# A change to a kernel

A Trainium2 kernel in raw Bass. Each change is traced through the code before it is run; then its result is given, and at the end why.

## The inputs

From the reference program:

~~~python
D_MODEL = 1024
BATCH = 1
SEQ = 512
DEPTH = 2
DEC_BATCH = 8
DEC_SEQ = 4
PAST_LEN = 2048
PAGE_SIZE = 128
N_HEADS = 8
N_KV_HEADS = 2
HEAD_DIM = D_MODEL // N_HEADS
KV_GROUP = N_HEADS // N_KV_HEADS
ROT_DIM = HEAD_DIM // 4
IDX_HEADS = 8
IDX_DIM = 64
IDX_ROT = IDX_DIM // 4
TOPK_MAX = 256
CONV_CH = D_MODEL
CONV_W = 3
D_FF = 4 * D_MODEL
N_META = 16
ROPE_THETA = 500000.0
QBLK = 128
LN_EPS = 1e-5
ALPHA = (2 * DEPTH) ** 0.25
BETA = (8 * DEPTH) ** -0.25
Q_W = N_HEADS * HEAD_DIM
KV_W = N_KV_HEADS * HEAD_DIM
IQ_W = IDX_HEADS * IDX_DIM
SPLITS = (Q_W, KV_W, KV_W, IQ_W, IDX_DIM, IDX_HEADS, CONV_CH, CONV_CH, CONV_CH, D_MODEL, D_MODEL)
P_TOTAL = Q_W + 2 * KV_W + IQ_W + IDX_DIM + IDX_HEADS + 3 * CONV_CH + 2 * D_MODEL
kernel_name = 'dsa_shortconv_gated_hybrid_step'
_drawn_inputs = setup_inputs
def setup_inputs(seed: int = 0) -> dict:
    key = jax.random.key(seed)
    ks = jax.random.split(key, 24)
    n_pages = PAST_LEN // PAGE_SIZE
    n_pool = (DEC_BATCH * n_pages * 5) // 4
    f32 = jnp.float32
    nrm = lambda k, s: jax.random.normal(k, s, f32)
    perm = jax.random.permutation(ks[0], n_pool)[:DEC_BATCH * n_pages]
    return {
        'x_prompt': nrm(ks[1], (BATCH, SEQ, D_MODEL)),
        'x_sample': nrm(ks[2], (DEC_BATCH, DEC_SEQ, D_MODEL)),
        'cache_k': nrm(ks[3], (DEPTH, n_pool, PAGE_SIZE, N_KV_HEADS, HEAD_DIM)),
        'cache_v': nrm(ks[4], (DEPTH, n_pool, PAGE_SIZE, N_KV_HEADS, HEAD_DIM)),
        'cache_idx_k': nrm(ks[5], (DEPTH, n_pool, PAGE_SIZE, IDX_DIM)),
        'state_conv': nrm(ks[6], (DEPTH, DEC_BATCH, CONV_W - 1, CONV_CH)),
        'page_table': perm.reshape(DEC_BATCH, n_pages).astype(jnp.int32),
        'meta_tokens': nrm(ks[7], (N_META, D_MODEL)),
        'w_in': nrm(ks[8], (DEPTH, D_MODEL, P_TOTAL)) * D_MODEL ** -0.5,
        'conv_w': nrm(ks[9], (DEPTH, CONV_W, CONV_CH)) * CONV_W ** -0.5,
        'w_attn_out': nrm(ks[10], (DEPTH, Q_W, D_MODEL)) * Q_W ** -0.5,
        'w_conv_out': nrm(ks[11], (DEPTH, CONV_CH, D_MODEL)) * CONV_CH ** -0.5,
        'w_o': nrm(ks[12], (DEPTH, D_MODEL, D_MODEL)) * (D_MODEL ** -0.5 * BETA),
        'ln1_g': 1.0 + 0.02 * nrm(ks[13], (DEPTH, D_MODEL)),
        'ln1_b': 0.02 * nrm(ks[14], (DEPTH, D_MODEL)),
        'w_up': nrm(ks[15], (DEPTH, D_MODEL, D_FF)) * D_MODEL ** -0.5,
        'w_down': nrm(ks[16], (DEPTH, D_FF, D_MODEL)) * (D_FF ** -0.5 * BETA),
        'ln2_g': 1.0 + 0.02 * nrm(ks[17], (DEPTH, D_MODEL)),
        'ln2_b': 0.02 * nrm(ks[18], (DEPTH, D_MODEL)),
    }
def setup_inputs(seed=0):
    import zlib
    import numpy as np
    out = dict(_drawn_inputs(seed))
    spreads = {}
    factors = {}
    for name, (base, spread) in spreads.items():
        noise = np.random.default_rng([zlib.crc32(name.encode()), seed]).standard_normal(out[name].shape)
        drawn = base * np.exp(spread * noise) if base else spread * noise
        out[name] = __import__('jax').numpy.asarray(drawn.astype(out[name].dtype))
    for name, factor in factors.items():
        out[name] = (out[name] * factor).astype(out[name].dtype)
    return out
~~~

## The kernel

This version passes the check below. Parts that the changes do not touch are left out, as marked.

~~~python
from contextlib import ExitStack, contextmanager
import concourse.bass as bass
from concourse import mybir
F32 = mybir.dt.float32
F32R = mybir.dt.float32r
BF16 = mybir.dt.bfloat16
I32 = mybir.dt.int32
U32 = mybir.dt.uint32
ACT = mybir.ActivationFunctionType
ALU = mybir.AluOpType
AX_X = mybir.AxisListType.X
P = 128
DM = 1024
KC = DM // P
DEPTH = 2
SEQ, N_META = 512, 16
RP = SEQ + N_META
NB, NS = 8, 4
RS = NB * NS
R = RP + RS
RH = R // 2
HEADS, KVH, HD = 8, 2, 128
GRP = HEADS // KVH
IH, ID = 8, 64
ROT, IDX_ROT = HD // 4, ID // 4
HEAD_LINKS = 16
KV_W = KVH * HD
PAST, PAGE = 2048, 128
NPG = PAST // PAGE
TPP = PAST // P
KEYS_S = PAST + RS
# ... lines 32 to 47 left out
TILES = [(0, 128), (128, 128), (256, 128), (384, 128), (512, 16), (528, 32)]
PTILES = TILES[:5]
KW = [min(c + 128, RP) for c, _ in PTILES]
USES = (73, 72)
SLOT_USES = (62, 62, 6, 5, 5, 5)
PAIR_USES = 60
READY, HIDDEN = 56, 38
QH, GA, GATES, CONV, GB, AO, WO, MLP = -1, 0, 1, 4, 5, 6, 7, 8
P1_SLOT, P1_SLOT_USE = (2, 3, 4, 5, 0, 1, 2, 4, 5), (0, 0, 0, 0, 0, 0, 1, 1, 1)
ORDER = (4, 0, 1, 2, 3)
def phase_use(s, ph):
    return (9, 8)[s] + 4 * ph
def slot_use(ph):
    return 5 + 4 * ph
def gate_use(k, hh, i):
    n = 3 * hh + k
    return n % 2, i * 3 + (phase_use(n % 2, GATES) + n // 2)
def gate_slot_use(k, hh, i):
    return i * 3 + (slot_use(GATES) + (3 * hh + k) // 2)
JOBS = ([(0, 0), (0, 1), (0, 4), (0, 2), (0, 3)] + [(c, r) for c in (1, 2, 3) for r in range(4)]
# ... lines 68 to 73 stand in the diff
    return 512 * (j % 2)
# ... lines 75 to 80 stand in the diff
    eng.sem_inc(started, 1)
class Chain:
    def __init__(self, eng, sem, started):
        self.eng, self.sem, self.started, self.base, self.k = eng, sem, started, 0, 0
    def link(self, ins, alone=False):
        ins.then_inc(self.sem, 1)
        self.k += 1
        self.eng.wait_ge(self.sem, self.base + self.k)
        if alone:
            apart(self.eng, self.started)
    def wait(self, behind=0):
# ... lines 92 to 105 left out
def trunk_program(nc, a):
    with ExitStack() as ctx:
        def sb(name, shape, dt):
            return ctx.enter_context(nc.sbuf_tensor(name, shape, dt))
# ... lines 110 to 113 left out
        def at(name, shape, dt, off):
            return nc.alloc_sbuf_tensor_at(name, shape, dt, offset=off)
        BIG = KC * R * 4
        X = sb("X", [P, KC, R], F32)
        off_axh, off_axl, off_ahh, off_ahl = (arena(n, BIG) for n in ("r_axh", "r_axl", "r_ahh", "r_ahl"))
        AXh, AXl = at("AXh", [P, KC, R], F32R, off_axh), at("AXl", [P, KC, R], F32R, off_axl)
        AHh, AHl = at("AHh", [P, KC, R], F32R, off_ahh), at("AHl", [P, KC, R], F32R, off_ahl)
        KVB = [[at(f"KVB{s}{b4}", [P, 4, KV_W], F32, o + 4096 * b4) for b4 in range(4)]
               for s, o in enumerate((off_ahh, off_ahl + 1536))]
        assert off_ahl == off_ahh + BIG
# ... lines 124 to 130 stand in the diff
        RSTD = at("RSTD", [P, R], F32, off_q + 4 * R)
        XS, SS = at("XS", [P, R], F32, off_q + 8 * R), at("SS", [P, R], F32, off_q + 12 * R)
        off_sg = arena("r_sg", BIG)
# ... lines 134 to 140 stand in the diff
        for r in range(1, 5):
            TK.append(at(f"TK{r}", [P, KW[r]], F32, o))
            o += 4 * KW[r]
# ... lines 144 to 152 stand in the diff
        QCOS, QSIN = at("QCOS", [32, R], F32, off_u + 4480), at("QSIN", [32, R], F32, off_u + 6720)
        KI, KD = at("KI", [P, R], F32, off_u + 8960), at("KD", [P, R], F32, off_u + 11200)
        KDl = at("KDl", [P, R], F32R, off_u + 11200)
        QS = at("QS", [P, NB, IH, NS], F32, off_u + 13440)
        PP = [at(f"PP{i}", [P, RP], F32, off_u + 4576 + 2112 * i) for i in range(2)]
        PPT = [at(f"PPT{i}", [P, 512], F32, off_u + 8800 + 2048 * i) for i in range(2)]
        QT = at("QT", [P, KVH, GRP * 16], F32, off_u + 12896)
        BLK = at("BLK", [P, P], F32, off_u + 13408)
        bs = at("bs", [P, 16], F32, off_u + 13920)
        MS = at("MS", [RS, KEYS_S], BF16, off_u)
        QP = at("QP", [P, NB, KVH, HEADS, NS], F32, off_u + 4160)
        KTR = [at(f"KTR{i}", [P, 512], F32, off_u + 6208 + 2048 * i) for i in range(4)]
        MT = [at(f"MT{i}", [P, R], F32, off_u + 2240 * i) for i in range(4)]
        NAT = [at(f"NAT{i}", [P, DM], F32, off_u + 4096 * i) for i in range(2)]
        ST = [sb(f"ST{s}", [P, KC, P], F32) for s in range(2)]
        WH = [sb(f"WH{s}", [P, KC, P], F32R) for s in range(2)]
# ... lines 169 to 172 left out
        KT = sb("KT", [P, KVH, R], F32)
        VN = sb("VN", [P, 6, KV_W], F32)
        off_m = arena("r_m", 2 * sum(KW[1:]) + 4 * KEYS_S)
        MP, o = [None], off_m
        for r in range(1, 5):
            MP.append(at(f"MP{r}", [P, KW[r]], BF16, o))
            o += 2 * KW[r]
        TKX, ZK = at("TKX", [P, 544], F32, o), at("ZK", [P, 544], F32, o + 2176)
        JK = at("JK", [P, 544], BF16, o + 4352)
        PS_S = at("PS_S", [P, KEYS_S], F32, off_m)
        O_S = at("O_S", [P, KV_W], F32, off_m + 8320)
# ... lines 184 to 190 stand in the diff
        WKN = at("WKN", [P, 6, ID + IH], F32, off_w)
        CSN = at("CSN", [P, 2, P], F32, off_w)
        ident = sb("ident", [P, P], F32)
        identb = sb("identb", [P, P], BF16)
        repb = sb("repb", [16, GRP * 16], BF16)
# ... lines 196 to 214 left out
        eps, one = sb("eps", [P, 1], F32), sb("one", [P, 1], F32)
        PS = [ctx.enter_context(nc.psum_tensor(f"PS{s}", [P, 2, 512], F32)) for s in range(2)]
        PB = ctx.enter_context(nc.psum_tensor("PB", [P, 4, 512], F32))
        HALF = [PS[i // 2][:, i % 2, 0:RH] for i in range(4)]
        def k_bank(t):
# ... lines 220 to 225 stand in the diff
            return PS[t % 2] if t < 4 else PB[:, 2 * (t - 4):2 * (t - 4) + 2, :]
        def x_rows(t, hb):
            return x_banks(t)[:, hb, :].rearrange("p (c r) -> p c r", r=P)[:, :, 0:XT[t][1]]
        def sem(name):
            return ctx.enter_context(nc.semaphore(name))
        loaded = [sem(f"loaded{s}") for s in range(2)]
        hi_done = [sem(f"hi_done{s}") for s in range(2)]
        lo_done = [sem(f"lo_done{s}") for s in range(2)]
        mm_done = [sem(f"mm_done{s}") for s in range(6)]
        half_mm, half_ea, half_ed, v1_ev = sem("half_mm"), sem("half_ea"), sem("half_ed"), sem("v1_ev")
        hid_ready = sem("hid_ready")
        evac_done = [sem(f"evac_done{s}") for s in range(2)]
        started = sem("started")
        a_ready = sem("a_ready")
        dve_own = sem("dve_own")
# ... lines 241 to 244 left out
        ki_ready, kv_ready, q_ready = sem("ki_ready"), sem("kv_ready"), sem("q_ready")
        qi_split = sem("qi_split")
        ki_t, ki_e, wi_mm, wib_ready = sem("ki_t"), sem("ki_e"), sem("wi_mm"), sem("wib_ready")
        kv_t, kv_e = sem("kv_t"), sem("kv_e")
        out_small = sem("out_small")
        out_k, out_v = [sem(f"out_k{i}") for i in range(2)], sem("out_v")
        sc_mm, sc_relu, sc_acc = sem("sc_mm"), sem("sc_relu"), sem("sc_acc")
        kit_t, kit_e, ss_step, ss_mm, ss_relu = (sem("kit_t"), sem("kit_e"), sem("ss_step"), sem("ss_mm"),
                                                 sem("ss_relu"))
# ... lines 254 to 256 left out
        inv_done = sem("inv_done")
# ... lines 258 to 284 left out
        def _(sp):
            def load(s, n, src):
                sp.wait_ge(lo_done[s], n + 1)
# ... lines 288 to 306 left out
            for l in range(DEPTH):
                def use(s, n):
                    return l * USES[s] + n
# ... lines 310 to 350 left out
        def _(pool):
# ... lines 352 to 452 left out
        def _(pe):
            for s in range(6):
                pe.sem_inc(mm_done[s], 1)
            def products(out, slot, hi, lo, k, r0, r1):
                for x, y in ((WH[slot], hi), (WL[slot], hi), (WH[slot], lo)):
                    mm = pe.matmul(out, x[:, k, :], y[:, k, r0:r1], start=(k == 0 and y is hi and x is WH[slot]),
                                   stop=(k == KC - 1 and y is lo))
                return mm
            def unit(s, u, e, hi, lo, ready=None, slot=None, out=None, after=a_ready):
                slot, out = s if slot is None else slot, PS[s] if out is None else out
                pe.wait_ge(lo_done[s], u + 2)
                if e is not None:
                    pe.wait_ge(evac_done[s], e + 1)
                for k in range(KC):
                    if ready is not None:
                        pe.wait_ge(after, ready + k)
                    mm = pair_products(out, slot, hi, lo, k)
                mm.then_inc(mm_done[slot], 1)
            def pair_products(out, slot, hi, lo, k):
                for x, y in ((WH[slot], hi), (WL[slot], hi), (WH[slot], lo)):
                    for h in range(2):
                        mm = pe.matmul(out[:, h, 0:RH], x[:, k, :], y[:, k, RH * h:RH * h + RH],
                                       start=(k == 0 and y is hi and x is WH[slot]), stop=(k == KC - 1 and y is lo))
                return mm
            def half_unit(i, s, u, slot, ev, hi, lo, ready=None):
                h = i // 6
                if h == 0:
                    pe.wait_ge(lo_done[s], u + 2)
                if ev is not None:
                    pe.wait_ge(*ev)
                for k in range(KC):
                    if ready is not None:
                        pe.wait_ge(a_ready, ready + k)
                    mm = products(HALF[i % 4], slot, hi, lo, k, RH * h, RH * h + RH)
                if h == 0:
                    mm.then_inc(half_mm, 1)
                else:
                    mm.then_inc(mm_done[slot], 1)
# ... lines 491 to 501 left out
            for t, (c0, n) in enumerate(XT):
# ... lines 503 to 505 left out
                for c in range(KC):
                    tr = pe.transpose(x_banks(t)[:, c // 4, P * (c % 4):P * (c % 4) + n],
                                      XIN[t][0:n, P * c:P * c + P], ident[0:n, 0:n])
                tr.then_inc(setup_t, 1)
            pe.wait_ge(setup_e, 4)
            apart(pe, started)
            for l in range(DEPTH):
                def use(s, n):
                    return l * USES[s] + n
# ... lines 515 to 529 left out
                    pe.transpose(PB[:, 0, 0:112], PALL[0:112, :], ident[0:112, 0:112]).then_inc(params_t, 1)
                for i in range(6, 12):
                    p1_half(i)
                pe.wait_ge(half_ea, l * 24 + 10)
                unit(0, use(0, 3), l * PAIR_USES, AXh, AXl, slot=2)
# ... lines 535 to 544 stand in the diff
                    tr = pe.transpose(PB[0:n, 0, 80 * t:80 * t + 72], KI[0:72, c0:c0 + n], ident[0:72, 0:72])
                tr.then_inc(ki_t, 1)
# ... lines 547 to 556 stand in the diff
                    for h in range(KVH):
                        pe.transpose(PB[0:n, 2 + t % 2, P * h:P * h + P], KT[:, h, c0:c0 + n], ident[:, :])
# ... lines 559 to 623 stand in the diff
                        pe.matmul(PB[32 * b:32 * b + 32, 0, :], WIB[:, g, :], RELU_S[g][:, 512 * b:512 * b + 512],
                                  start=(g == 0), stop=(g == 1))
                for g in range(2):
# ... lines 627 to 636 stand in the diff
                    for _ in range(n):
                        u, k = gate_k[0] // KC, gate_k[0] % KC
                        s = u % 2
                        if k == 0:
                            pe.wait_ge(lo_done[s], use(s, phase_use(s, GATES) + u // 2 + 2))
                            pe.wait_ge(evac_done[s], l * PAIR_USES + slot_use(GATES) + u // 2 + 1)
                        mm = pair_products(PS[s], s, AXh, AXl, k)
                        if k == KC - 1:
                            mm.then_inc(mm_done[s], 1)
                        gate_k[0] += 1
                def p_logits(j):
# ... lines 648 to 655 left out
                    for k0 in range(0, KW[r], 512):
                        k1 = min(k0 + 512, KW[r])
# ... lines 658 to 662 left out
                        mm = pe.matmul(bank, q, KT[:, n, k0:k1], start=False, stop=True)
                    mm.then_inc(lp_mm, 1)
                def p_transposes(j):
# ... lines 666 to 671 left out
                    for kt in range(keys(r)):
                        k1 = min(P, KW[r] - P * kt)
                        tr = pe.transpose(PB[0:k1, 2, m * kt:m * kt + m], PP[j % 2][0:m, P * kt:P * kt + k1],
                                          ident[0:m, 0:m])
                    tr.then_inc(pp_t, 1)
                def p_values(j):
# ... lines 678 to 685 left out
                    for kt in range(keys(r)):
                        k1 = min(P, KW[r] - P * kt)
                        mm = pe.matmul(PB[:, 3, 0:m], VN[0:k1, kt, HD * n:HD * n + HD],
                                       PPT[j % 2][0:k1, m * kt:m * kt + m], start=(kt == 0), stop=(kt == keys(r) - 1))
                    mm.then_inc(op_mm, 1)
# ... lines 691 to 701 left out
                pe.wait_ge(q_ready, l + 1)
# ... lines 703 to 727 left out
                def gb_products(n):
                    for _ in range(n):
                        u, k = gb_k[0] // KC, gb_k[0] % KC
                        s = u % 2
                        if k == 0:
                            pe.wait_ge(lo_done[s], l * USES[s] + phase_use(s, GB) + u // 2 + 2)
                            if u == 0:
                                pe.wait_ge(evac_done[0], l * PAIR_USES + slot_use(GB) + 1)
                            else:
                                pe.wait_ge(evac_done[1 - s], l * PAIR_USES + slot_use(GB) + (u - 1) // 2 + 2)
                        mm = pair_products(PS[0], s, AXh, AXl, k)
# ... lines 739 to 747 left out
                def o_transposes(g):
                    pe.wait_ge(os_e, l * 2 + g + 1)
                    for n in range(KVH):
                        tr = pe.transpose(PB[:, 3, KV_W + P * n:KV_W + P * n + P], O_S[:, HD * n:HD * n + HD], ident[:, :])
                    tr.then_inc(ot_t, 1)
                for g in range(2):
                    def k_transposes(t):
# ... lines 755 to 762 left out
                        for j in range(4):
                            tr = pe.transpose(bank[:, P * j:P * j + P], KVB[c % 2][b4][:, j, HD * n:HD * n + HD], ident[:, :])
# ... lines 765 to 768 left out
                    def logits(q):
# ... lines 770 to 774 left out
                        for b4 in range(4):
                            mm = pe.matmul(PB[32 * b4:32 * b4 + 32, c, :],
# ... lines 777 to 801 left out
                    def pt_transposes(c):
# ... lines 803 to 805 left out
                        for j in range(w):
                            tr = pe.transpose(bank[0:kn, P * j:P * j + P],
                                              PS_S[:, 512 * c + P * j:512 * c + P * j + kn], ident[:, :])
                        tr.then_inc(pt_t, 1)
                    def values(c):
# ... lines 811 to 815 left out
                        for j in range(w):
                            for b4 in range(4):
# ... lines 818 to 821 left out
                                mm = pe.matmul(out_s[32 * b4:32 * b4 + 32, :], pt, vv,
# ... lines 823 to 846 left out
                for h in range(2):
                    for k in range(KC):
# ... lines 849 to 852 left out
                        mm = products(PS[0][:, h, 0:RH], 0, AXh, AXl, k, RH * h, RH * h + RH)
# ... lines 854 to 914 left out
            for t, (c0, n) in enumerate([(16 + P * j, P) for j in range(4)] + [(RP, RS)]):
# ... lines 916 to 922 left out
                for c in range(KC):
                    tr = pe.transpose(PS[t % 2][0:n, c // 4, P * (c % 4):P * (c % 4) + P], X[:, c, c0:c0 + n], ident[:, :])
                tr.then_inc(y_t, 1)
        @block.scalar
        def _(act):
            def high(s, u, slot, w):
                act.wait_ge(loaded[s], u * 16 + 16)
                act.wait_ge(mm_done[slot], w + 1)
                act.copy(WH[slot][:, :, :], ST[s][:, :, :]).then_inc(hi_done[s], 1)
            def halves(dst):
                return dst.rearrange("p (h r) -> p h r", h=2)
            def evac(s, u, w, fn):
                high(s, u + 1, s, w + 1)
                act.wait_ge(mm_done[s], w + 2)
                apart(act, started)
                fn().then_inc(evac_done[s], 1)
# ... lines 939 to 941 left out
            def half_done(l, group, i, slot, w):
                if i < 6:
                    act.wait_ge(half_mm, l * 24 + 6 * group + i + 1)
                else:
                    act.wait_ge(mm_done[slot], l * SLOT_USES[slot] + w + 2)
# ... lines 947 to 952 left out
            def ln_root(q):
                h = q % 2
                act.wait_ge(ln_var, q + 1)
                act.activation(SD[:, RH * h:RH * h + RH], PB[:, 2 * h + 1, 0:RH], ACT.Sqrt, bias=eps[:, 0:1]).then_inc(ln_sd, 1)
            def ln_shift(q, c0, c1):
                h, j = q % 2, q // 2 % 2
                for c in range(c0, c1):
# ... lines 960 to 962 left out
                    act.activation(x, x, ACT.Identity, bias=b).then_inc(ln_aff, 1)
# ... lines 964 to 987 left out
            for l in range(DEPTH):
                def use(s, n):
                    return l * USES[s] + n
                dsts = (QI[:, 0, :], QI[:, 1, :], QI[:, 2, :], QI[:, 3, :], KI[:, :], KT[:, 0, :])
                def p1_half(i):
                    half_done(l, 0, i, P1_SLOT[i % 6], 0)
                    h = i // 6
                    act.copy(dsts[i % 6][:, RH * h:RH * h + RH], HALF[i % 4]).then_inc(half_ea, 1)
# ... lines 996 to 1018 left out
                for s in range(2):
                    if s == 1:
                        p1_half(11)
                    high(s, use(s, phase_use(s, QH)), s, l * SLOT_USES[s] + slot_use(QH))
                for s, slot, dst in ((0, 2, KT[:, 1, :]), (1, 4, VT[:, 0, :])):
                    act.wait_ge(mm_done[slot], l * SLOT_USES[slot] + 3)
# ... lines 1025 to 1036 stand in the diff
                act.copy(WKN[0:RS, 5, :], PB[0:RS, 0, 400:472]).then_inc(ki_e, 1)
                act.wait_ge(ki_e, l + 1)
                act.dma_start(a["o_ik"][l:l + 1, 0, 0:512, :].rearrange("o (t p) d -> (o p) t d", p=P),
                              WKN[:, 0:4, 0:ID]).then_inc(out_small, 16)
                act.dma_start(a["o_ik"][l:l + 1, 0, 512:RP, :].rearrange("o p d -> (o p) d"),
# ... lines 1042 to 1047 stand in the diff
                        act.wait_ge(out_k[t % 2], l * 48 + 16 * (t // 2))
                    act.copy(KNS[t % 2][0:n, :], PB[0:n, 2 + t % 2, 0:256])
                    act.copy(VN[0:n, t, :], PB[0:n, 2 + t % 2, 256:512]).then_inc(kv_e, 1)
                    act.wait_ge(kv_e, l * 6 + t + 1)
                    apart(act, started)
                    if t < 5:
                        kd = a["o_k"][l:l + 1, 0, c0:c0 + n].rearrange("o r h d -> (o r) (h d)")
                        vd = a["o_v"][l:l + 1, 0, c0:c0 + n].rearrange("o r h d -> (o r) (h d)")
                    else:
                        kd = a["o_ks"][l:l + 1].rearrange("o b s h d -> (o b s) (h d)")
# ... lines 1058 to 1110 stand in the diff
                act.wait_ge(mp_ready, l + 1)
                apart(act, started)
                for n in range(KVH):
                    e = act.copy(QT[:, n, :].rearrange("p (h s) -> p h s", h=GRP), Q[:, GRP * n:GRP * n + GRP, SEQ:RP])
                e.then_inc(qst_done, 1)
                jobs = l * len(JOBS)
# ... lines 1117 to 1126 left out
                def p_norm(j):
# ... lines 1128 to 1130 left out
                    act.mul(PP[j % 2][0:m, 0:KW[r]], PP[j % 2][0:m, 0:KW[r]], stp[0:m, j % 2, 3:4]).then_inc(pp_norm, 1)
                def p_out(j):
# ... lines 1133 to 1137 left out
                    else:
                        act.copy(Q[:, c, P * r:P * r + P], PB[:, 3, 0:P]).then_inc(op_e, 1)
# ... lines 1140 to 1142 left out
                def gate_h(u):
                    s = u % 2
                    act.wait_ge(mm_done[s], l * SLOT_USES[s] + slot_use(GATES) + u // 2 + 2)
# ... lines 1146 to 1150 left out
                    act.copy(UE[:, 2 + RP:UE_W].rearrange("p (b t) -> p b t", t=6)[:, :, 2:6],
                             PS[s][:, 1, RP - RH:RH].rearrange("p (b t) -> p b t", t=NS)).then_inc(evac_done[s], 1)
# ... lines 1153 to 1166 left out
                act.copy(CSN[0:16, 1, :], PB[0:16, 0, P:2 * P]).then_inc(cso_e, 1)
# ... lines 1168 to 1178 left out
                def gb(u):
                    s = u % 2
                    high(s, use(s, phase_use(s, GB) + u // 2 + 1), s, l * SLOT_USES[s] + slot_use(GB) + u // 2 + 1)
                    act.wait_ge(mm_done[s], l * SLOT_USES[s] + slot_use(GB) + u // 2 + 2)
# ... lines 1183 to 1185 left out
                    act.activation(halves(GE[:, :]), PS[0][:, :, 0:RH], ACT.Exp, scale=-1.0).then_inc(evac_done[s], 1)
                    act.wait_ge(evac_done[s], l * PAIR_USES + slot_use(GB) + u // 2 + 2)
                    act.activation(GE[:, :], GE[:, :], ACT.Identity, bias=one[:, 0:1]).then_inc(inv_done, 1)
                gb(0)
                act.wait_ge(qp_ready, l + 1)
                for g in range(2):
                    def k_copies(t0, t1):
                        for t in range(t0, t1):
# ... lines 1194 to 1198 left out
                            act.copy(KTR[t % 4][:, :], k_bank(t)).then_inc(kt_e, 1)
# ... lines 1200 to 1331 left out
            for t, (c0, n) in enumerate([(16 + P * j, P) for j in range(4)] + [(RP, RS)]):
# ... lines 1333 to 1335 left out
                act.copy(NAT[t % 2][0:n, :], PS[t % 2][0:n].rearrange("p b k -> p (b k)")).then_inc(y_e, 1)
                act.wait_ge(y_e, t + 1)
                dst = a["o_y"][0, P * t:P * t + P, :] if t < 4 else a["o_ys"].rearrange("b s d -> (b s) d")
                act.dma_start(dst, NAT[t % 2][0:n, :]).then_inc(out_y[t % 2], 16)
# ... lines 1340 to 1343 left out
        def apart_drain(eng):
            apart(eng, started)
            return eng.drain()
        @block.vector
        def _(dve):
            own = Chain(dve, dve_own, started)
            for s in range(2):
                dve.sem_inc(evac_done[s], 1)
# ... lines 1352 to 1354 left out
            for t, (c0, n) in enumerate(XT):
                dve.wait_ge(setup_e, t + 1)
                apart(dve, started)
                dve.tensor_tensor(AXl[:, :, c0:c0 + n], X[:, :, c0:c0 + n], AXh[:, :, c0:c0 + n].bitcast(F32),
                                  ALU.subtract).then_inc(setup_l, 1)
                if t in (3, 5):
                    dve.wait_ge(setup_l, t + 1)
                    apart_drain(dve).then_inc(a_ready, KC)
# ... lines 1363 to 1371 left out
            def split(hi, lo, src):
                own.link(dve.tensor_copy(hi, src))
                dve.tensor_tensor(lo, src, hi.bitcast(F32), ALU.subtract).then_inc(a_ready, 1)
            def chunk(t, c):
                return t[:, bass.ds(c, 1), :].rearrange("p o r -> p (o r)")
            def halves(v):
                return v.rearrange("p (h r) -> p h r", h=2)
# ... lines 1379 to 1385 left out
            def ln_squares_sum(q):
# ... lines 1387 to 1390 left out
                dve.tensor_tensor(SS[:, RH * h:RH * h + RH], SQ[:, 0, :], SQ[:, 1, :], ALU.add).then_inc(ln_red, 1)
# ... lines 1392 to 1395 left out
            def ln_scale(q, c0, c1, lows=True):
                h, j = q % 2, q // 2 % 2
                rows = slice(RH * h, RH * h + RH)
                for c in range(c0, c1 + 2 * (c1 == KC)):
# ... lines 1400 to 1402 left out
                    if c > 1 and lows:
                        dve.wait_ge(ln_aff, q * KC + c - 1)
                        dve.tensor_tensor(AXl[:, c - 2, rows], X[:, c - 2, rows], AXh[:, c - 2, rows].bitcast(F32),
                                          ALU.subtract).then_inc(a_ready, 1)
            for l in range(DEPTH):
                def use(s, n):
                    return l * USES[s] + n
# ... lines 1410 to 1425 left out
                for c in range(4):
                    dve.wait_ge(half_ea, l * 24 + max(8, 7 + c))
                    rope(QI[:, c, :], ICOS[:, :], ISIN[:, :], rope_swap(IDX_ROT // 2), ROPE[:, :])
                for hp in range(2):
                    for par in range(2):
                        dve.tensor_copy(QS[ID * hp:ID * hp + ID, :, par::2, :],
                                        QI[ID * par:ID * par + ID, :, RP:R].rearrange("p c (b s) -> p b c s", s=NS))
                dve.wait_ge(half_ea, l * 24 + 11)
# ... lines 1434 to 1439 stand in the diff
                    else:
# ... lines 1441 to 1461 stand in the diff
                dve.wait_ge(wi_mm, l + 1)
                dve.tensor_copy(SCT[:, :], PB[:, 1, P:2 * P])
                for g in range(2):
                    e = dve.scalar_tensor_tensor(WIB[:, g, :], PB[:, 1, 0:RS], SC_WI, pick[:, g, :], ALU.mult, ALU.mult)
                e.then_inc(wib_ready, 1)
                j = 0
                for r in range(1, 5):
                    c0, n = PTILES[r]
                    for h in range(IH):
                        dve.wait_ge(sc_relu, l * 32 + j + 1)
                        if j > 0:
                            dve.wait_ge(sc_acc, l * 32 + j)
                        w = WKN[0:n, r, ID + h:ID + h + 1]
                        if h == 0:
                            e = dve.tensor_scalar(TK[r][0:n, :], RELU_P[j % 2][0:n, 0:KW[r]], w, None, ALU.mult)
                        else:
# ... lines 1478 to 1484 stand in the diff
                    e = dve.scalar_tensor_tensor(TK[r][0:n, P * r:P * r + n], caus[0:n, 0:n], NEG_KEY,
                                                 TK[r][0:n, P * r:P * r + n], ALU.mult, ALU.add)
                own.link(e)
                with own.fori(TOPK_P // 8, 8):
                    for r in range(1, 5):
                        n = PTILES[r][1]
                        own.wait(behind=3)
                        own.count(dve.max(top[0:n, r - 1, :], TK[r][0:n, :]))
                    for r in range(1, 5):
                        n = PTILES[r][1]
# ... lines 1495 to 1497 left out
                dve.wait_ge(kv_e, l * 6 + 6)
# ... lines 1499 to 1853 left out
~~~

## The check

Each version is built for the chip and then run in the instruction-level simulator with its race detector on. The run must end, and the outputs must be finite and agree with the reference within bounds. A version can fail by a data race, a semaphore race, a deadlock, NaN or inf, wrong values, a read of memory that it has not written, or a refusal by the build. The simulator fills memory that was never written with NaN and refuses most reads of bytes that still belong to an earlier tile.

## Change 1, to the kernel above

~~~diff
--- before.py
+++ after.py
@@ -68,6 +68,7 @@
         + [(4, 0), (4, 4), (4, 1), (4, 2), (4, 3)] + [(c, r) for c in (5, 6, 7) for r in range(4)])
 ROWS = (P, P, P, P, GRP * 16)
 FILL = [(3, 3 if j % 3 < 2 and j < 33 else 2) for j in range(len(JOBS))]
+GA_FILL = (2,) * 26 + (6, 6)
 STEPS = 45
 WIDE = 4 * 544
 def job_col(j):
@@ -75,6 +76,8 @@
 def gates_done(j):
     done = [sum(a + b for a, b in FILL[:i]) // KC for i in (j, j + 1)]
     return range(done[0], done[1])
+def ga_done(i):
+    return range(sum(GA_FILL[:i]) // KC, sum(GA_FILL[:i + 1]) // KC)
 def keys(r):
     return (KW[r] + P - 1) // P
 def apart(eng, started):
@@ -124,7 +127,6 @@
         GE = at("GE", [P, R], F32, off_ahh + 16384)
         XIN = [at(f"XIN{t}", [P, DM], F32, off_ahh + 4096 * t) for t in range(6)]
         IKB = [at(f"IKB{g}", [P, 4, TPP, ID], F32, o) for g, o in enumerate((off_ahh, off_ahl))]
-        RELU_S = [at(f"RELU_S{g}", [P, KEYS_S], F32, o) for g, o in enumerate((off_ahh, off_ahl))]
         off_q = arena("r_q", BIG)
         Q = at("Q", [P, KC, R], F32, off_q)
         SD = at("SD", [P, R], F32, off_q)
@@ -134,7 +136,6 @@
         SG = at("SG", [P, KC, R], F32, off_sg)
         QI = at("QI", [P, 4, R], F32, off_sg)
         QIl = at("QIl", [P, 4, R], F32R, off_sg)
-        KIT = [at(f"KIT{i}", [P, 512], F32, off_sg + 4 * 4 * R + i * 2048) for i in range(4)]
         off_bb = arena("r_bb", BIG)
         BB = at("BB", [P, KC, R], F32, off_bb)
         TK, o = [None], off_bb
@@ -144,9 +145,11 @@
         KNS = [at(f"KNS{i}", [P, KV_W], F32, o + 1024 * i) for i in range(2)]
         RELU_P = [at(f"RELU_P{i}", [P, RP], F32, o + 2048 + 2112 * i) for i in range(2)]
         ROPE = at("ROPE", [P, R], F32, o + 2048 + 4224)
+        KIT = [at(f"KIT{i}", [P, 512], F32, o + 2048 * (i + 1)) for i in range(4)]
         assert off_bb + 8192 <= o + 2048 + 4224
         KDh = at("KDh", [P, RP], F32R, o + 2048 + 4224 + 4 * R)
         off_u = arena("r_u", 14528)
+        RELU_S = [at(f"RELU_S{g}", [P, KEYS_S], F32, o) for g, o in enumerate((off_u, off_ahh))]
         UE = at("UE", [P, UE_W], F32, off_u)
         CY = at("CY", [P, R], F32, off_u + 2336)
         ICOS, ISIN = at("ICOS", [P, R], F32, off_u), at("ISIN", [P, R], F32, off_u + 2240)
@@ -184,7 +187,7 @@
         VT = at("VT", [P, KVH, R], F32, off_m)
         PALL = at("PALL", [P, P], F32, off_m + 1024)
         SCN = at("SCN", [P, P], F32, off_m + 2 * 4 * R)
-        QIh = [at(f"QIh{c}", [P, RP], F32R, off_m + (8 * R + 4 * P + 4 * RP * c if c < 3 else 0)) for c in range(4)]
+        QIh = [at(f"QIh{c}", [P, RP], F32R, off_m + 8 * R + 4 * P + 4 * RP * c if c < 3 else off_u) for c in range(4)]
         SELF = at("SELF", [RS, 2, P], F32, off_m)
         SQ = at("SQ", [P, KC, RH], F32, off_m)
         off_w = arena("r_w", 6 * (ID + IH) * 4)
@@ -220,6 +223,8 @@
             return (PS[1][:, 0, :], PS[1][:, 1, :], PB[:, 2, :])[t % 3] if t < 16 else PS[1][:, 1 - t % 2, :]
         def pt_bank(c):
             return PB[:, c, :] if c < 3 else PS[1][:, c - 3, :]
+        def sc_bank(j):
+            return 2 - 2 * (j % 2)
         V1 = PB[:, 2:4, 0:RH]
         XT = [(0, 16)] + [(16 + P * j, P) for j in range(4)] + [(RP, RS)]
         def x_banks(t):
@@ -535,10 +540,22 @@
                 pe.wait_ge(half_ea, l * 24 + 12)
                 unit(1, use(1, 3), l * PAIR_USES, AXh, AXl, slot=4)
                 unit(0, use(0, 4), None, AXh, AXl, slot=5, out=PB[:, 2:4, :])
-                apart(pe, started)
-                with pe.Fori(0, 4) as i:
-                    for s in range(2):
-                        unit(s, l * USES[s] + i + phase_use(s, QH), l * PAIR_USES + i + slot_use(QH), AXh, AXl)
+                def column_chunks(ph):
+                    at_k = [0]
+                    def go(n):
+                        for _ in range(n):
+                            u, k = at_k[0] // KC, at_k[0] % KC
+                            s = u % 2
+                            if k == 0:
+                                pe.wait_ge(lo_done[s], use(s, phase_use(s, ph) + u // 2 + 2))
+                                pe.wait_ge(evac_done[s], l * PAIR_USES + slot_use(ph) + u // 2 + 1)
+                            mm = pair_products(PS[s], s, AXh, AXl, k)
+                            if k == KC - 1:
+                                mm.then_inc(mm_done[s], 1)
+                            at_k[0] += 1
+                    return go
+                q_chunks, ga_chunks = column_chunks(QH), column_chunks(GA)
+                q_chunks(KC)
                 pe.wait_ge(ki_ready, l + 1)
                 apart(pe, started)
                 for t, (c0, n) in enumerate(TILES):
@@ -547,10 +564,36 @@
                 pe.matmul(PB[:, 1, 0:RS], expand[ID:ID + IH, :], KI[ID:ID + IH, RP:R], start=True, stop=True)
                 pe.wait_ge(state_in, l * 16 + 16)
                 pe.transpose(PB[:, 1, P:2 * P], SCN[:, :], ident[:, :]).then_inc(wi_mm, 1)
+                pe.wait_ge(qi_split, l + 1)
+                pe.wait_ge(v1_ev, l + 1)
+                j = 0
+                for r in range(1, 5):
+                    c0, n = PTILES[r]
+                    for h in range(IH):
+                        if j >= 2:
+                            pe.wait_ge(sc_relu, l * 32 + j - 1)
+                            apart(pe, started)
+                        if j == 1:
+                            pe.wait_ge(ki_e, l + 1)
+                            pe.wait_ge(wib_ready, l + 1)
+                            apart(pe, started)
+                        hp = slice(ID * (h % 2), ID * (h % 2) + ID)
+                        for k0 in range(0, KW[r], 512):
+                            k1 = min(k0 + 512, KW[r])
+                            for i, (x, y) in enumerate(((QIh[h // 2], KDh), (QIl[:, h // 2], KDh), (QIh[h // 2], KDl))):
+                                mm = pe.matmul(PB[0:n, sc_bank(j) + k0 // 512, 0:k1 - k0], x[hp, c0:c0 + n], y[hp, k0:k1],
+                                               start=(i == 0), stop=(i == 2))
+                        mm.then_inc(sc_mm, 1)
+                        if j < 28:
+                            q_chunks(2)
+                        else:
+                            ga_chunks(GA_FILL[j - 28])
+                        j += 1
                 pe.wait_ge(kv_ready, l + 1)
                 for s in range(2):
                     pe.wait_ge(evac_done[s], l * PAIR_USES + 2)
-                pe.wait_ge(v1_ev, l + 1)
+                pe.wait_ge(sc_relu, l * 32 + 32)
+                apart(pe, started)
                 for t, (c0, n) in enumerate(TILES):
                     if t >= 2:
                         pe.wait_ge(kv_e, l * 6 + t - 1)
@@ -559,65 +602,44 @@
                         tr = pe.transpose(PB[0:n, 2 + t % 2, 256 + P * h:256 + P * h + P], VT[:, h, c0:c0 + n],
                                           ident[:, :])
                     tr.then_inc(kv_t, 1)
-                pe.wait_ge(qi_split, l * 2 + 1)
-                for s in range(2):
-                    pe.wait_ge(evac_done[s], l * PAIR_USES + slot_use(GA) + 1)
-                j = 0
-                for r in range(1, 5):
-                    c0, n = PTILES[r]
-                    for h in range(IH):
-                        if j >= 2:
-                            pe.wait_ge(sc_relu, l * 32 + j - 1)
-                            apart(pe, started)
-                        if j == 6:
-                            pe.wait_ge(qi_split, l * 2 + 2)
-                            apart(pe, started)
-                        hp = slice(ID * (h % 2), ID * (h % 2) + ID)
-                        for k0 in range(0, KW[r], 512):
-                            k1 = min(k0 + 512, KW[r])
-                            for i, (x, y) in enumerate(((QIh[h // 2], KDh), (QIl[:, h // 2], KDh), (QIh[h // 2], KDl))):
-                                mm = pe.matmul(PS[j % 2][0:n, k0 // 512, 0:k1 - k0], x[hp, c0:c0 + n], y[hp, k0:k1],
-                                               start=(i == 0), stop=(i == 2))
-                        mm.then_inc(sc_mm, 1)
-                        j += 1
+                    ga_chunks(GA_FILL[4 + t])
                 pe.wait_ge(ik_in, (l + 1) * (16 * NB))
-                pe.wait_ge(ki_e, l + 1)
-                pe.wait_ge(wib_ready, l + 1)
-                pe.wait_ge(kv_e, l * 6 + 6)
-                pe.wait_ge(sc_relu, l * 32 + 32)
                 def ik_transposes(t):
                     g, jh, j = t // 8, t // 4 % 2, t % 4
-                    if t >= 4:
-                        pe.wait_ge(kit_e, l * 16 + t - 3)
+                    if t >= 2:
+                        pe.wait_ge(kit_e, l * 16 + t - 1)
                     for i in range(4):
                         tok = 8 * jh + 2 * i
-                        tr = pe.transpose(PB[:, j, P * i:P * i + P],
+                        tr = pe.transpose(PB[:, t % 2, P * i:P * i + P],
                                           IKB[g][:, j, tok:tok + 2, :].rearrange("p t d -> p (t d)"), ident[:, :])
                     tr.then_inc(kit_t, 1)
-                for t in range(4):
-                    ik_transposes(t)
-                for q in range(4):
-                    g, jh = q // 2, q % 2
+                def ik_scores(q):
+                    g = q // 2
                     pe.wait_ge(kit_e, l * 16 + 4 * q + 4)
+                    if q == 0:
+                        pe.wait_ge(kv_e, l * 6 + 6)
+                    else:
+                        pe.wait_ge(ss_relu, l * 5 + q)
                     apart(pe, started)
-                    if q == 2:
-                        pe.wait_ge(ss_relu, l * 3 + 1)
-                        apart(pe, started)
                     for par in range(2):
                         for j in range(4):
-                            mm = pe.matmul(PS[par][32 * j:32 * j + 32, jh, :],
+                            mm = pe.matmul(PB[32 * j:32 * j + 32, 2 + par, :],
                                            QS[ID * par:ID * par + ID, 4 * g + j].rearrange("p h s -> p (h s)"),
                                            KIT[j][ID * par:ID * par + ID, :], start=True, stop=True)
                     mm.then_inc(ss_step, 1)
-                    if q < 3:
-                        for t in range(4 * q + 4, 4 * q + 8):
-                            ik_transposes(t)
+                for t in range(16):
+                    ik_transposes(t)
+                    ga_chunks(GA_FILL[10 + t])
+                    if t % 4 == 0 and t > 0:
+                        ik_scores(t // 4 - 1)
+                ik_scores(3)
                 for b in range(NB):
                     b4 = 32 * (b % 4)
                     mm = pe.matmul(PB[b4:b4 + 32, 0, 32 * (b // 4):32 * (b // 4) + 32],
                                    QS[0:ID, b].rearrange("p h s -> p (h s)"), KD[0:ID, RP:R], start=True, stop=True)
                 mm.then_inc(ss_mm, 1)
-                pe.wait_ge(ss_relu, l * 3 + 3)
+                ga_chunks(GA_FILL[26])
+                pe.wait_ge(ss_relu, l * 5 + 5)
                 apart(pe, started)
                 for g in range(2):
                     for b in range(4):
@@ -627,10 +649,7 @@
                     mm = pe.matmul(PB[0:RS, 1, 0:RS], WIB[:, g, :], RELU_S[g][:, PAST:KEYS_S],
                                    start=(g == 0), stop=(g == 1))
                 mm.then_inc(w_mm, 1)
-                apart(pe, started)
-                with pe.Fori(0, 4) as i:
-                    for s in range(2):
-                        unit(s, l * USES[s] + i + phase_use(s, GA), l * PAIR_USES + i + slot_use(GA), AXh, AXl)
+                ga_chunks(GA_FILL[27])
                 jobs = l * len(JOBS)
                 gate_k = [0]
                 def gate_products(n):
@@ -1025,12 +1044,18 @@
                     act.copy(halves(dst), PS[s][:, :, 0:RH]).then_inc(evac_done[s], 1)
                 act.wait_ge(mm_done[5], l * SLOT_USES[5] + 3)
                 act.copy(halves(VT[:, 1, :]), V1).then_inc(v1_ev, 1)
-                apart(act, started)
-                with act.Fori(0, 4) as i:
-                    for s in range(2):
-                        evac(s, l * USES[s] + i + phase_use(s, QH), l * SLOT_USES[s] + i + slot_use(QH),
-                             lambda: act.copy(halves(Q[:, bass.ds(i * 2 + s, 1), :].rearrange("p o r -> p (o r)")),
-                                              PS[s][:, :, 0:RH]))
+                def q_evac(u):
+                    s, i = u % 2, u // 2
+                    evac(s, l * USES[s] + i + phase_use(s, QH), l * SLOT_USES[s] + i + slot_use(QH),
+                         lambda: act.copy(halves(Q[:, u, :]), PS[s][:, :, 0:RH]))
+                def ga_evac(u):
+                    s, i = u % 2, u // 2
+                    evac(s, l * USES[s] + i + phase_use(s, GA), l * SLOT_USES[s] + i + slot_use(GA),
+                         lambda: act.activation(halves(SG[:, u, :]), PS[s][:, :, 0:RH], ACT.Exp, scale=-1.0))
+                    act.wait_ge(evac_done[s], l * PAIR_USES + i + slot_use(GA) + 2)
+                    apart(act, started)
+                    act.activation(SG[:, u, :], SG[:, u, :], ACT.Identity, bias=one[:, 0:1]).then_inc(inv_done, 1)
+                q_evac(0)
                 act.wait_ge(ki_t, l + 1)
                 act.copy(WKN[:, 0:4, :], PB[:, 0, 0:320].rearrange("p (t d) -> p t d", t=4)[:, :, 0:72])
                 act.copy(WKN[0:16, 4, :], PB[0:16, 0, 320:392])
@@ -1042,6 +1067,22 @@
                               WKN[0:16, 4, 0:ID]).then_inc(out_small, 16)
                 act.dma_start(a["o_iks"][l:l + 1].rearrange("o b s d -> (o b s) d"),
                               WKN[0:RS, 5, 0:ID]).then_inc(out_small, 16)
+                j = 0
+                for r in range(1, 5):
+                    n = PTILES[r][1]
+                    for h in range(IH):
+                        act.wait_ge(sc_mm, l * 32 + j + 1)
+                        if j >= 2:
+                            act.wait_ge(sc_acc, l * 32 + j - 1)
+                        act.activation(RELU_P[j % 2][0:n, 0:KW[r]],
+                                       PB[0:n, sc_bank(j):sc_bank(j) + 2].rearrange("p b k -> p (b k)")[:, 0:KW[r]],
+                                       ACT.Relu).then_inc(sc_relu, 1)
+                        if j % 4 == 3 and j < 28:
+                            q_evac(j // 4 + 1)
+                        if j >= 28:
+                            for u in ga_done(j - 28):
+                                ga_evac(u)
+                        j += 1
                 for t, (c0, n) in enumerate(TILES):
                     act.wait_ge(kv_t, l * 6 + t + 1)
                     if t >= 2:
@@ -1058,53 +1099,39 @@
                         vd = a["o_vs"][l:l + 1].rearrange("o b s h d -> (o b s) (h d)")
                     act.dma_start(kd, KNS[t % 2][0:n, :]).then_inc(out_k[t % 2], 16)
                     act.dma_start(vd, VN[0:n, t, :]).then_inc(out_v, 16)
+                    for u in ga_done(4 + t):
+                        ga_evac(u)
+                def relu_scores(q):
+                    act.wait_ge(ss_step, l * 4 + q + 1)
+                    for par in range(2):
+                        k0 = 1024 * par + 512 * (q % 2)
+                        e = act.activation(RELU_S[q // 2][:, k0:k0 + 512], PB[:, 2 + par, :], ACT.Relu)
+                    e.then_inc(ss_relu, 1)
                 act.wait_ge(q_ready, l + 1)
-                j = 0
-                for r in range(1, 5):
-                    n = PTILES[r][1]
-                    for h in range(IH):
-                        act.wait_ge(sc_mm, l * 32 + j + 1)
-                        if j >= 2:
-                            act.wait_ge(sc_acc, l * 32 + j - 1)
-                        act.activation(RELU_P[j % 2][0:n, 0:KW[r]],
-                                       PS[j % 2][0:n].rearrange("p b k -> p (b k)")[:, 0:KW[r]],
-                                       ACT.Relu).then_inc(sc_relu, 1)
-                        j += 1
-                def relu_group(g):
-                    act.wait_ge(ss_step, l * 4 + 2 * g + 2)
-                    for par in range(2):
-                        e = act.activation(RELU_S[g][:, 1024 * par:1024 * par + 1024],
-                                           PS[par][:, :, :].rearrange("p j t -> p (j t)"), ACT.Relu)
-                    e.then_inc(ss_relu, 1)
+                act.wait_ge(sc_acc, l * 32 + 32)
+                apart(act, started)
                 for t in range(16):
                     act.wait_ge(kit_t, l * 16 + t + 1)
                     if t >= 4:
                         act.wait_ge(ss_step, l * 4 + t // 4)
-                    act.copy(KIT[t % 4][:, :], PB[:, t % 4, :]).then_inc(kit_e, 1)
-                    if t == 11:
-                        relu_group(0)
-                relu_group(1)
+                    act.copy(KIT[t % 4][:, :], PB[:, t % 2, :]).then_inc(kit_e, 1)
+                    if t % 4 == 0 and t > 0:
+                        relu_scores(t // 4 - 1)
+                    for u in ga_done(10 + t):
+                        ga_evac(u)
+                relu_scores(3)
                 act.wait_ge(ss_mm, l + 1)
                 for g in range(2):
                     e = act.activation(RELU_S[g][:, PAST:KEYS_S], PB[:, 0, RS * g:RS * g + RS], ACT.Relu)
                 e.then_inc(ss_relu, 1)
+                for u in ga_done(26):
+                    ga_evac(u)
                 act.wait_ge(w_mm, l + 1)
                 act.copy(TKX[:, 0:512], PB[:, 0, :]).then_inc(tks_past, 1)
                 act.dma_start(ZK[:, :], a["c_kidx"]).then_inc(blk_in, 16)
                 act.dma_start(BLK[:, :], a["c_blk"]).then_inc(blk_in, 16)
-                def plus_one(s, e, dst, c):
-                    act.wait_ge(evac_done[s], e + 2)
-                    apart(act, started)
-                    v = dst[:, bass.ds(c, 1), :].rearrange("p o r -> p (o r)")
-                    act.activation(v, v, ACT.Identity, bias=one[:, 0:1]).then_inc(inv_done, 1)
-                def minus_exp(s, u, w, dst, c):
-                    evac(s, u, w, lambda: act.activation(halves(dst[:, bass.ds(c, 1), :].rearrange("p o r -> p (o r)")),
-                                                         PS[s][:, :, 0:RH], ACT.Exp, scale=-1.0))
-                apart(act, started)
-                with act.Fori(0, 4) as i:
-                    for s in range(2):
-                        minus_exp(s, l * USES[s] + i + phase_use(s, GA), l * SLOT_USES[s] + i + slot_use(GA), SG, i * 2 + s)
-                        plus_one(s, l * PAIR_USES + i + slot_use(GA), SG, i * 2 + s)
+                for u in ga_done(27):
+                    ga_evac(u)
                 act.wait_ge(ue_init, l + 1)
                 act.wait_ge(out_k[0], l * 48 + 48)
                 act.wait_ge(out_k[1], l * 48 + 48)
@@ -1434,6 +1461,15 @@
                 rope(KI[0:ID, :], ICOS[0:ID, :], ISIN[0:ID, :], rope_swap(IDX_ROT // 2), ROPE[0:ID, :])
                 dve.tensor_copy(KD[0:ID, :], KI[0:ID, :])
                 dve.tensor_copy(KD[ID:P, :], KI[0:ID, :]).then_inc(ki_ready, 1)
+                def in_parts(hi, lo, v):
+                    own.link(dve.tensor_copy(hi, v))
+                    return dve.tensor_tensor(lo, v, hi.bitcast(F32), ALU.subtract)
+                dve.wait_ge(ki_ready, l + 1)
+                apart(dve, started)
+                in_parts(KDh[:, :], KDl[:, 0:RP], KD[:, 0:RP])
+                for c in range(4):
+                    e = in_parts(QIh[c][:, :], QIl[:, c, 0:RP], QI[:, c, 0:RP])
+                e.then_inc(qi_split, 1)
                 for h in range(KVH):
                     if h == 0:
                         dve.wait_ge(half_ea, l * 24 + 12)
@@ -1441,21 +1477,11 @@
                         dve.wait_ge(evac_done[0], l * PAIR_USES + 2)
                     rope(KT[0:32, h, :], QCOS[:, :], QSIN[:, :], rope_swap(ROT // 2), ROPE[0:32, :])
                 apart_drain(dve).then_inc(kv_ready, 1)
-                def in_parts(hi, lo, v):
-                    own.link(dve.tensor_copy(hi, v))
-                    return dve.tensor_tensor(lo, v, hi.bitcast(F32), ALU.subtract)
-                in_parts(KDh[:, :], KDl[:, 0:RP], KD[:, 0:RP])
-                for c in range(3):
-                    e = in_parts(QIh[c][:, :], QIl[:, c, 0:RP], QI[:, c, 0:RP])
-                e.then_inc(qi_split, 1)
-                for c in range(KC):
+                def q_rope(c):
                     s = c % 2
                     dve.wait_ge(evac_done[s], l * PAIR_USES + slot_use(QH) + c // 2 + 2)
                     rope(Q[0:32, c, :], QCOS[:, :], QSIN[:, :], rope_swap(ROT // 2), ROPE[0:32, :])
-                apart_drain(dve).then_inc(q_ready, 1)
-                dve.wait_ge(kv_e, l * 6 + 6)
-                apart(dve, started)
-                in_parts(QIh[3][:, :], QIl[:, 3, 0:RP], QI[:, 3, 0:RP]).then_inc(qi_split, 1)
+                q_rope(0)
                 dve.wait_ge(ki_e, l + 1)
                 dve.tensor_scalar(WKN[:, 1:4, ID:ID + IH], WKN[:, 1:4, ID:ID + IH], SC_WI, None, ALU.mult)
                 own.link(dve.tensor_scalar(WKN[0:16, 4, ID:ID + IH], WKN[0:16, 4, ID:ID + IH], SC_WI, None, ALU.mult))
@@ -1478,7 +1504,10 @@
                             e = dve.scalar_tensor_tensor(TK[r][0:n, :], RELU_P[j % 2][0:n, 0:KW[r]], w, TK[r][0:n, :],
                                                          ALU.mult, ALU.add)
                         e.then_inc(sc_acc, 1)
+                        if j % 4 == 1 and j > 1:
+                            q_rope(j // 4)
                         j += 1
+                apart_drain(dve).then_inc(q_ready, 1)
                 dve.wait_ge(sc_acc, l * 32 + 32)
                 for r in range(1, 5):
                     n = PTILES[r][1]
~~~

### Trace

1. Hunks in order.
- `GA_FILL`, `ga_done`: 28 steps of gate-A chunks.
- `RELU_S`: `off_ahh`/`off_ahl` become `off_u`/`off_ahh`.
- `KIT`: from `off_sg` to `o + 2048*(i+1)` in `r_bb`.
- `QIh[3]`: from `off_m` to `off_u`.
- `sc_bank`: prompt scores use PB pairs 2-3 and 0-1 instead of PS.
- PE: Q and GA loops become `column_chunks`, interleaved with scores, KV transposes and index-key work; ik transposes use PB 0-1, ik scores PB 2-3; `qi_split` counts 1 per layer, `ss_relu` 5.
- ACT: `q_evac`, `ga_evac`, `relu_scores` in matching positions.
- DVE: the splits move before the KT rope; `q_rope` is interleaved with accumulation; `q_ready` comes after the scores.

2. Chunk totals. Q: 8 up front plus 2 for j = 0..27 gives 64 = 8 units of KC. GA: 26*2 + 6 + 6 = 64. Indices: j 28..31 use 0..3, KV t uses 4..9, ik t uses 10..25, then 26 and 27. All are consumed once on both engines. `ga_done` yields u=0 at 3, 1 at 7, 2 at 11, 3 at 15, 4 at 19, 5 at 23. At 26, 52//8=6 and 58//8=7 give u=6; at 27, u=7. Counts close.

3. Does the PS handshake still count? `slot_use(QH)` = 1 and `phase_use(0,QH)` = 5. Q unit 0 waits `evac_done[0]` at 2, met by the initial 1 and the KT[1] evacuation. `q_evac(0)` waits `mm_done[0]` at 3: initial 1, P1 use, Q unit 0. It then raises `evac_done[0]` to 3, which `q_rope(0)` waits for (1+0+2). After four Q units it is 6, and GA unit 0 waits for 5+1 = 6. `ga_evac(0)` waits for 5+0+2 = 7 after its own increment. These agree.

4. Deadlock in the prompt score loop? `q_evac(1)` stands after ACT j=3, and PE ends unit 1 at j=3. PE starts unit 3 at j=8, needing unit 1 evacuated. DVE `q_rope(1)` at j=5 needs only that same evacuation; `q_rope(7)` at j=29 needs `q_evac(7)` at ACT j=27. ACT at j needs `sc_acc` through j-2, which DVE posts before its rope. `wib_ready`, needed by PE at j=1, needs `q_rope(0)`, `ki_e` and `wi_mm`, all issued before j=1. No cycle.

5. Score banks. Even j use PB 2-3; V1 lives there, closed by `pe.wait_ge(v1_ev, l + 1)`. Odd j use PB 0-1, where WKN transposes, the expand matmul and SCN sat; `ki_e` covers the ACT reads. Does `wib_ready` also cover the SCT copy? That copy precedes the WIB operations on the strict FIFO VectorE queue, and the increment is on the last WIB, so yes. j>=2 waits `sc_relu` j-1, the evacuation of j-2 on the same banks. The widest row, 528 columns, uses 512 + 16 in two banks, and the ACT view takes both. Chunks use PS, so no bank is shared.

6. `QIh[3]` takes bytes 0..2112 of `r_u`, over ICOS. The last printed ICOS reader is the KI rope, before the KD copies; `dve.wait_ge(ki_ready, l + 1)` then proves those done before `in_parts`. The Trainium skill's page "VectorE: DVE Perf Modes" warns that queue order alone does not make a read-after-write safe; this wait also covers KD and the QI ropes. QIl shares QI's bytes: `own.link` orders the high copy before the in-place subtract, and QS reads only columns RP:R, which the split leaves alone.

7. `QIh[0..2]` start at `off_m` + 4992 and end at 11328; the arena is 3360 + 8320 = 11680. SCN at 4480..4992 and VT at 0..4480 are clear. VT no longer carries QIh[3], so its later transposes still read V. The DVE MP writes remain behind `dve.wait_ge(kv_e, l * 6 + 6)`.

8. SG over QIl. Does gate A destroy low parts that scores still read? SG chunks 0..3 cover QI's 8960 bytes. The earliest write is `ga_evac(0)` at ACT j=31, after `act.wait_ge(sc_mm, l * 32 + j + 1)` = 32, so every score matmul is complete. Later chunks are later still. The old KIT bytes at 8960 are vacated.

9. KIT in `r_bb`. KW[1:] sums to 1680, so `o` is `off_bb` + 6720. KIT spans `o`+2048..10240: RELU_P (to 6272), ROPE (to 8512) and part of KDh (to 10624). KNS ends at 2048, so outgoing K DMAs are untouched. ACT first waits `q_ready`, on a DVE drain after the last `q_rope`, and `sc_acc` 32, which implies relu reads and score matmuls over KDh are finished. TK ends at `o`, so top-k is clear.

10. `RELU_S[0]` is 8320 bytes, 0..8320 of `r_u`: ICOS, QIh[3], QCOS and part of QSIN. Its first write, `relu_scores(0)`, follows the same `q_ready` and `sc_acc` waits. KI begins at 8960, so KD, KDl and QS survive. `RELU_S[1]` covers half of IKB[0], needed for t = 0..7. Its first write is `relu_scores(2)`, behind `ss_step` 3; `ik_scores(2)` is issued after transposes through t=12. Closed. PAST columns 2048..2080 are filled by the last relu pair before `w_mm`.

11. Index-key loop. t=0,1 write PB 0,1 after `sc_relu` 32. t=2 waits `kit_e` 1, t=15 waits 14. KIT slot 0 is rewritten at ACT t=4 after `ss_step` 1; PE issues `ik_transposes(4)` then `ik_scores(0)`, which needs only `kit_e` 4. So ACT t=4 is released. At t=8, `ik_scores(1)` needs `kit_e` 8 and `ss_relu` 1, both posted by ACT at or before t=7; ACT t=8 then gets `ss_step` 2. At the end `ik_scores(3)` needs `kit_e` 16 while ACT t=15 needs `ss_step` 3, already issued. Bank 2-3 first use waits `kv_e` 6. Columns 1024*par + 512*(q%2) equal the old layout.

12. GA inside that loop: unit 4 starts at i=16 (t=6) and needs unit 2 evacuated at ACT t=1. Unit 7 starts within i=26 and needs unit 5, evacuated at t=13. PE issues the i=26 chunks before waiting `ss_relu` 5, and ACT posts that relu before `ga_evac(6)`. The `w_mm` wait on ACT precedes `ga_evac(7)`, and PE signals `w_mm` before chunk 27. No cycle in printed code.

13. `ss_mm` writes PB 0 after `kit_e` 16; the following matmuls write PB 0-1 after `ss_relu` 5. Each layer totals 4+1 relus. The KV transposes wait `sc_relu` 32 before reusing PB 2-3.

14. Unseen: the Pool order of low parts against its page fetches, the UE initialisation that shares `off_u` with `RELU_S[0]`, and any other waits on the recounted semaphores. A Pool fetch waiting for `w_mm` ahead of gate-A low parts would hang, and an early UE fill would race. The printed lines do not show either.

15. Operands are legal: ACT and DVE touch PSUM, Pool gains nothing, matmuls stay within a bank, and arenas do not grow. The riskiest access is `RELU_S[0]` over the rope tables and QIh[3], closed by `act.wait_ge(q_ready, l + 1)` and `act.wait_ge(sc_acc, l * 32 + 32)`. No printed fault remains; a pass is forecast, with the unseen Pool and UE lines as the residual risk.

Verdict before the run: it passes the check (chance of passing: 71 in 100).

### Result

The version passed the check. It also gave the right result on a Trainium2 chip.

## Why change 1 passed

A near version failed with a data race:

~~~text
RaceCondition: Single-core race (core 0)
READ(KD_102) without proper synchronization with prior op WRITE(KD_102) which is DVE instruction #41, but this READ is only synchronized with DVE instructions through #40.
Prior Instruction I-19237 : DVE TensorCopy wait:S[dve_own]>=18 out=[dt.float32@KD_102_set:[[560, 64], [1, 560]]] in=[dt.float32@KI_101_set:[[560, 64], [1, 560]]] 
Current Instruction I-19239 : DVE TensorCopy out=[dt.float32r@KDh_92_set:[[528, 128], [1, 528]]] in=[dt.float32@KD_102_set:[[560, 128], [1, 528]]]  update:S[dve_own]++1
~~~

From that version to this one:

~~~diff
--- before.py
+++ after.py
@@ -1465,4 +1465,6 @@
                     own.link(dve.tensor_copy(hi, v))
                     return dve.tensor_tensor(lo, v, hi.bitcast(F32), ALU.subtract)
+                dve.wait_ge(ki_ready, l + 1)
+                apart(dve, started)
                 in_parts(KDh[:, :], KDl[:, 0:RP], KD[:, 0:RP])
                 for c in range(4):
~~~

The easiest place to break was the new position of the splits. `in_parts(KDh[:, :], KDl[:, 0:RP], KD[:, 0:RP])` now stands directly after the two KD copies. Before the change, the two KT ropes, with their `half_ea` and `evac_done[0]` waits, and the drain of `apart_drain(dve).then_inc(kv_ready, 1)` stood in between; likely they gave the ordering, though the body of `rope` is not printed.

`dve.wait_ge(ki_ready, l + 1)` replaces that separation. `ki_ready` is raised by the second copy, `KD[ID:P, :]`, and VectorE is strict FIFO, so the value also means that the first copy is done.

The near version lacks this wait and the `apart` after it. Its message names I-19239, the copy of 128 partitions of KD into KDh, reading after I-19237, a 64-partition write of KD from KI, on the same engine. The reader was synchronized only through DVE #40, and the write is #41. I-19237 is likely the `KD[0:ID, :]` copy, since it shows the `dve_own` wait and no update.

The rule is in the message and in the Trainium skill's VectorE page: queue order on one engine does not make a read after write safe; a semaphore wait does. What the near version does on a chip was not run.

The trace in hindsight. The forecast was right. Step 6 decided it: it quotes `dve.wait_ge(ki_ready, l + 1)`, says that the wait "also covers KD", and cites the same-engine warning that the near version's message bears out. Step 15 ranked `RELU_S[0]` as the riskiest access instead; its waits hold as stated.

No step's conclusion is false here. Two details are incomplete: step 11 says that `ik_scores(0)` "needs only `kit_e` 4", but it also waits for `kv_e` 6, which the step's own end names and ACT posts before that loop; and step 10's list of what `RELU_S[0]` covers leaves out ISIN, which lies at bytes 2240..4480 behind the same waits. The recount agrees on the 64 Q and 64 GA chunks, `evac_done[0]` at 2, 3, 6 and 7, the 11328 of 11680 bytes in `r_m`, KIT's 2048..10240 against KDh's end at 10624, and `ss_relu` at 5 per layer.

Step 14 rested on left-out lines, the Pool order and the UE fill. The pass in the simulator shows neither a hang nor a race there, and the chip run gave the right result.

To carry over. When a change moves VectorE work so that a reader comes directly behind its producer on the same engine, check that a semaphore wait on that producer, or on a later compute instruction of the same queue, or an explicit drain, stands between them. Waits or drains in the code that used to lie between may have been the only ordering.
